# A change to a kernel

A Trainium2 kernel in Tile. Each change is traced through the code before it is run; then its result is given, and at the end why.

## The inputs

From the reference program:

~~~python
D_MODEL = 1024
BATCH = 1
SEQ = 1024
DEPTH = 1
CHUNK = 64
Q_BLOCK = 128
POOL_WINDOWS = (2, 4, 8, 16)
N_POOL_GROUPS = len(POOL_WINDOWS)
POOL_GROUP_DIM = D_MODEL // 8
POOL_DIM = N_POOL_GROUPS * POOL_GROUP_DIM
N_HEADS = 8
HEAD_DIM = D_MODEL // 16
V_HEAD_DIM = 2 * HEAD_DIM
QK_DIM = N_HEADS * 2 * HEAD_DIM
V_DIM = N_HEADS * V_HEAD_DIM
IN_DIM = POOL_DIM + 2 * QK_DIM + V_DIM
D_FF = 4 * D_MODEL
N_BRANCHES = 2
EPS = 1e-6
kernel_name = "hybrid_pool_diffattn_gated_encoder"
_drawn_inputs = setup_inputs
def setup_inputs(seed: int = 0) -> dict:
    key = jax.random.key(seed)
    ks = jax.random.split(key, 20)
    f32 = jnp.float32
    def nrm(k, shape, fan_in):
        return jax.random.normal(k, shape, f32) * (fan_in ** -0.5)
    def gain(k, shape):
        return 1.0 + 0.05 * jax.random.normal(k, shape, f32)
    return {
        "x": jax.random.normal(ks[0], (BATCH, SEQ, D_MODEL), f32),
        "g_mix": gain(ks[1], (DEPTH, D_MODEL)),
        "w_in": nrm(ks[2], (DEPTH, D_MODEL, IN_DIM), D_MODEL),
        "w_pool_grp": nrm(ks[3], (DEPTH, N_POOL_GROUPS, POOL_GROUP_DIM, POOL_GROUP_DIM), POOL_GROUP_DIM),
        "pool_scale": gain(ks[4], (DEPTH, POOL_DIM)),
        "g_q": gain(ks[5], (DEPTH, HEAD_DIM)),
        "g_k": gain(ks[6], (DEPTH, HEAD_DIM)),
        "lambda_qk": 0.1 * jax.random.normal(ks[7], (DEPTH, 4, HEAD_DIM), f32),
        "g_sub": gain(ks[8], (DEPTH, V_HEAD_DIM)),
        "w_branch_pool": nrm(ks[9], (DEPTH, POOL_DIM, D_MODEL), POOL_DIM),
        "w_branch_attn": nrm(ks[10], (DEPTH, V_DIM, D_MODEL), V_DIM),
        "w_gate": nrm(ks[11], (DEPTH, D_MODEL, N_BRANCHES * D_MODEL), D_MODEL),
        "b_gate": 0.01 * jax.random.normal(ks[12], (DEPTH, N_BRANCHES * D_MODEL), f32),
        "w_out": nrm(ks[13], (DEPTH, D_MODEL, D_MODEL), D_MODEL),
        "g_ffn": gain(ks[14], (DEPTH, D_MODEL)),
        "w_up": nrm(ks[15], (DEPTH, D_MODEL, D_FF), D_MODEL),
        "w_down": nrm(ks[16], (DEPTH, D_FF, D_MODEL), D_FF),
    }
def setup_inputs(seed=0):
    import zlib
    import numpy as np
    out = dict(_drawn_inputs(seed))
    spreads = {}
    factors = {'pool_scale': 2.671, 'g_q': 2.828, 'g_k': 2.782, 'g_sub': 2.739, 'b_gate': 8.0}
    for name, (base, spread) in spreads.items():
        noise = np.random.default_rng([zlib.crc32(name.encode()), seed]).standard_normal(out[name].shape)
        drawn = base * np.exp(spread * noise) if base else spread * noise
        out[name] = __import__('jax').numpy.asarray(drawn.astype(out[name].dtype))
    for name, factor in factors.items():
        out[name] = (out[name] * factor).astype(out[name].dtype)
    return out
~~~

## The kernel

This version passes the check below. Parts that the changes do not touch are left out, as marked.

~~~python
from contextlib import ExitStack, contextmanager
import concourse.bass as bass
import concourse.tile as tile
from concourse import mybir
from concourse.masks import make_identity
from concourse._compat import with_exitstack
F32 = mybir.dt.float32
F32R = mybir.dt.float32r
I32 = mybir.dt.int32
AF = mybir.ActivationFunctionType
ALU = mybir.AluOpType
AX = mybir.AxisListType
PSUM = bass.MemoryType.PSUM
DRAM = bass.MemoryType.DRAM
P = 128
S = 1024
D = 1024
NT = S // P
NK = D // P
H = 8
HD = 64
POOLD = 512
WINDOWS = (2, 4, 8, 16)
EPS = 1e-6
MASKED = 1.0e30
BIG = 3.0e38
LAMBDA_INIT = 0.2
N_U, N_W, N_RAW, N_V = 10, 8, 2, 6
N_FW, N_FR, N_GO, N_FO = 4, 4, 3, 2
N_Q, N_QN = 2, 2
N_Z, N_F, N_S, N_T = 2, 1, 2, 2
N_YU = 5
N_QKVW = 8 * H
N_AHEAD_B, N_AHEAD_A = 5, 3
PREP_AT = (10,14,18,22)
START = "x0 g w0 w1 w2u w3u x1 n0 c s0p s1 x2 s2p s3 x3 p"
NX = [-2, -1, 0, 0, 0, 1, 2, 3]
LX = [-2, -2, -2, -2, 0, 0, 1, 1]
FU = 170
N_SC = 8
N_GP = 1
FIRST_ACT = (
# ... lines 43 to 45 left out
FIRST_DVE = (
# ... lines 47 to 49 left out
FIRST_PE = "z00 tr10"
G_DIST, G_COLS = 1, 2
ON_DVE = "5674"
PACE, FILL = (2, 66), 48
N_OWN = 48
O = "B1 C2 H6 D3 R7 E4 F5 W-2 A0"
ORDER = [(w[0], int(w[1:])) for w in O.split()]
G_FIRST = 3
LATE = 700
# ... lines 59 to 81 left out
):
# ... lines 83 to 87 left out
    const = ctx.enter_context(tc.tile_pool(name="const", bufs=1))
    units = ctx.enter_context(tc.tile_pool(name="units", bufs=1))
    dram = ctx.enter_context(tc.tile_pool(name="dram", bufs=1, space=DRAM))
    mix = ctx.enter_context(ExitStack())
    hp0 = [mix.enter_context(tc.tile_pool(name=f"hp0{i}", bufs=4)) for i in "ab"]
    hp1 = [mix.enter_context(tc.tile_pool(name=f"hp1{i}", bufs=4)) for i in "ab"]
    rpool = mix.enter_context(tc.tile_pool(name="rpool", bufs=N_RAW))
    fp = mix.enter_context(tc.tile_pool(name="fp", bufs=1))
    hd = mix.enter_context(ExitStack())
    wpools = [hd.enter_context(tc.tile_pool(name="wq", bufs=N_W))]
    fos = hd.enter_context(ExitStack())
    fop = fos.enter_context(tc.tile_pool(name="fop", bufs=N_FO))
    attn = mix.enter_context(ExitStack())
    up = attn.enter_context(tc.tile_pool(name="up", bufs=N_U, side="right"))
    ph = attn.enter_context(ExitStack())
    sq_pool = ph.enter_context(tc.tile_pool(name="sq", bufs=1, side="right"))
    sp = ph.enter_context(tc.tile_pool(name="sp", bufs=1, side="right"))
    fqs = attn.enter_context(ExitStack())
    fq = fqs.enter_context(tc.tile_pool(name="fq", bufs=1, side="right"))
    ps_z = mix.enter_context(tc.tile_pool(name="ps_z", bufs=N_Z, space=PSUM))
    ps_f = mix.enter_context(tc.tile_pool(name="ps_f", bufs=N_F, space=PSUM))
    hcount = [0, 0]
    def htile(shape, dt, name, th):
        hcount[th] += 1
        return (hp1 if th else hp0)[(hcount[th] - 1) // 4 % 2].tile(shape, dt, tag="H", name=name)
    def ut(shape, dt, name):
        return up.tile(shape, dt, tag="U", name=name)
    def raw(shape, name):
        return rpool.tile(shape, F32, tag="raw", name=name)
    def f(ap):
        return ap.bitcast(F32)
    marks = {}
    def split(hi, lo, src, lo_eng=None, key=None):
        a = nc.scalar.copy(hi, src)
        b = (lo_eng or nc.vector).tensor_tensor(lo, src, f(hi), op=ALU.subtract)
        if key:
            marks[key + "h"], marks[key + "l"] = a.ins, b.ins
        return b
    def queue_behind(ins, first):
        tc.add_manual_dep(
            ins, first.name,
            mybir.DependencyInfo(mybir.DependencyClass.NoSync, mybir.DependencyReason.DATA),
            reason="issue order",
        )
    def in_turn(keys):
        keys = keys.split()
        for a, b in zip(keys, keys[1:]):
            queue_behind(marks[b], marks[a])
    def mm3(ps, lhs_hi, lhs_lo, rhs_hi, rhs_lo, first, last, more=False):
        kw = {"skip_group_check": True} if more else {}
        nc.tensor.matmul(ps, lhs_hi, rhs_hi, start=first, stop=False, **kw)
        nc.tensor.matmul(ps, lhs_hi, rhs_lo, start=False, stop=False, **kw)
        return nc.tensor.matmul(ps, lhs_lo, rhs_hi, start=False, stop=last, **kw).ins
    def wt(shape, name):
        return wpools[-1].tile(shape, F32R, tag="W", name=name)
    def fw_tile(shape, name):
        return fp.tile(shape, F32R, tag="fw", name=name, bufs=N_FW)
    def fo_tile(name):
        return fop.tile([P, 576], F32, tag="fo", name=name)
    def go_tile(name):
        return fp.tile([P, 512], F32, tag="go", name=name, bufs=N_GO)
    def fr_tile(shape, name):
        return fp.tile(shape, F32, tag="fr", name=name, bufs=N_FR)
    def fu_tile(name):
        return fq.tile([P, S], F32, tag="fu", name=name)
    def load_cols2(src, c0, name, tile_fn):
        rw = raw([P, 4, 2 * P], f"r{name}")
        nc.sync.dma_start(rw, src[0 : 4 * P, c0 : c0 + 2 * P].rearrange("(kk p) c -> p kk c", p=P))
        ws = []
        for j in range(2):
            w = tile_fn([P, 2, 4, P], f"w{name}_{j}")
            split(w[:, 0], w[:, 1], rw[:, :, j * P : (j + 1) * P], nc.gpsimd)
            ws.append([w])
        return ws
    def load_rows(src, r0, c0, name, tile_fn):
        rw = raw([P, 2, 512], f"r{name}")
        nc.sync.dma_start(rw, src[r0 : r0 + 2 * P, c0 : c0 + 512].rearrange("(kk p) c -> p kk c", p=P))
        ws = []
        for j in range(2):
            w = tile_fn([P, 2, 512], f"w{name}_{j}")
            split(w[:, 0], w[:, 1], rw[:, j, :])
            ws.append(w)
        return ws
    def proj_T(ps, ws, rhs, th, nk=NK):
        for k in range(nk):
            w = ws[k // 4]
            r_hi, r_lo = rhs(k, th)
            mm3(ps, w[:, 0, k % 4, :], w[:, 1, k % 4, :], r_hi, r_lo, k == 0, k == nk - 1)
        return ps
    def split_halves(rw, name, tile_fn):
        ts = []
        for th in range(2):
            t = tile_fn([P, 2, 512], F32R, f"{name}_{th}", th)
            split(t[:, 0, :], t[:, 1, :], rw[:, th * 512 : (th + 1) * 512])
            ts.append(t)
        return ts
    def load_split(src, r0, name, tile_fn):
        rw = raw([P, S], f"r{name}")
        loaded[name] = nc.sync.dma_start(rw, src[r0 : r0 + P, :]).ins
        return split_halves(rw, name, tile_fn)
    def y_scaled(d, rbs):
        rw = wpools[-1].tile([P, S], F32, tag="W", name=f"ry{d}")
        nc.sync.dma_start(rw, y_dram[d * P : (d + 1) * P, :])
        n = S // len(rbs)
        for i, rb in enumerate(rbs):
            js = slice(i * n, (i + 1) * n)
            nc.sync.dma_start(rb, r_dram[d][js].partition_broadcast(P))
            nc.vector.scalar_tensor_tensor(rw[:, js], rw[:, js], gs, rb, op0=ALU.mult, op1=ALU.mult)
        return rw
    def pair(t):
        return t[:, 0, :], t[:, 1, :]
    def branch_pool(d, ws, ps_fn):
        gs_ = [gate_half(d, th) for th in range(2)]
        for th in range(2):
            ps = proj_T(ps_fn(f"bp{d}_{th}"), ws, lambda k, th: pair(ypT[k][th]), th, nk=4)
            nc.vector.tensor_tensor(mp[d, th], ps, gs_[th], op=ALU.mult)
    identf = units.tile([P, P], F32, name="identf")
    make_identity(nc, identf)
    mhalf = const.tile([P, NT], F32, name="mhalf")
    nc.gpsimd.memset(mhalf, -0.5)
    ones = units.tile([P, P], F32R, name="ones")
    nc.gpsimd.memset(f(ones), 1.0)
    inv = const.tile([P, 16], F32, name="inv")
    for i in range(16):
        nc.gpsimd.memset(inv[:, i : i + 1], 1.0 / (i + 1))
    cols = const.tile([P, 24], F32, name="cols")
    gs = const.tile([P, 1], F32, name="gs")
    zero = const.tile([P, 1], F32, name="zero")
    y_dram = dram.tile([D, S], F32, name="y_dram")
    r_dram = dram.tile([H, S], F32, name="r_dram")
    p_dram = dram.tile([POOLD, S], F32, name="p_dram")
    g_dram = dram.tile([NK, P, 4, 512], F32, name="g_dram")
    s_dram = dram.tile([NK, 3, P, 4, P], F32, name="s_dram")
    yd = dram.tile([S, D], F32, name="yd")
    def rsq(dst, ss, n, c):
        first = nc.vector.tensor_scalar(dst, ss, c, EPS, op0=ALU.mult, op1=ALU.add).ins
        nc.gpsimd.tensor_tensor(dst, dst, mhalf[:, :n], op=ALU.pow)
        return first
    def norm_transpose(xt, gb, t, dst, hn, small, banks, halves=False):
        th, c0 = t // 4, (t % 4) * P
        ss = small.tile([P, 1], F32, tag="ss", name=f"ss{t}", bufs=2)
        rs = small.tile([P, 1], F32, tag="rs", name=f"rs{t}", bufs=2)
        if halves:
            s1 = small.tile([P, 1], F32, tag="ss1", name=f"ss1{t}")
# ... lines 232 to 241 left out
        for j in range(2):
# ... lines 243 to 247 left out
            ps = trp.tile([P, 512], F32, tag=trtag, name=f"hps{t}_{j}")
# ... lines 249 to 253 left out
            for i in range(2):
                kp = 2 * j + i
                src = ps[:, i * 256 : (i + 1) * 256].rearrange("p (a b) -> p a b", a=2)
                split(
                    dst[kp, th, 0][:, :, c0 : c0 + P], dst[kp, th, 1][:, :, c0 : c0 + P], src, key=f"T{t}{kp}"
                )
    def alloc_T(tile_fn, prefix, th):
        return {
            (kp, th, hl): tile_fn([P, 2, 512], F32R, f"{prefix}{kp}_{th}_{hl}", th)
            for kp in range(NK // 2)
            for hl in range(2)
        }
    with ExitStack() as pps:
        ps_s = pps.enter_context(tc.tile_pool(name="ps_s", bufs=N_S, space=PSUM))
        ps_o = pps.enter_context(tc.tile_pool(name="ps_o", bufs=1, space=PSUM))
        ps_t = pps.enter_context(tc.tile_pool(name="ps_t", bufs=N_T, space=PSUM))
        def s1(shape, dt, name, tag, bufs=1):
            return sq_pool.tile(shape, dt, tag=tag, name=name, bufs=bufs)
        xs, x_loads = {}, []
        def utf(shape, name):
            return ut(shape, F32, name)
        def kv_tiles(h):
            K = [ut([P, 2, 512], F32R, f"K{h}_{i}") for i in range(2)]
            V = [ut([P, 4, 2, P], F32R, f"V{h}_{i}") for i in range(2)]
            KV[h] = (K, V)
        def load_x(t):
            xs[t] = ut([P, D], F32, f"x{t}")
            for c in range(0, D, 512 if t == 0 else D):
                e = c + 512 if t == 0 else D
                x_loads.append(nc.sync.dma_start(xs[t][:, c:e], x[t * P : (t + 1) * P, c:e]).ins)
# ... lines 284 to 286 left out
        def load_w(h, kp, raw_fn=raw):
            rw = raw_fn([P, 2, 384], f"rqkv{h}_{kp}")
            for i in range(2):
                marks[f"lw{h}{2 * kp + i}"] = nc.sync.dma_start(
                    rw[:, i, :].rearrange("p (s c) -> p s c", s=3),
                    w_qkv[:, 2 * kp + i, :, h * P : (h + 1) * P],
                ).ins
            raws[h, kp] = rw
        def norm_x(t):
            if t % 4 == 0:
                hT.update(alloc_T(htile, "hT", t // 4))
            if FU >> t & 1:
                hn = fu_tile(f"hn{t}")
            else:
                hn = ut([P, D], F32, f"hn{t}")
            banks = [(ps_t, "tr"), (ps_s, "sc")][: 2 if t < N_SC else 1]
            gb = g_ps if t < N_GP else [gmb[:, 0:512], gmb[:, 512:D]]
            norm_transpose(xs.pop(t), gb, t, hT, hn, sp, banks, t == 0)
        def split_w(h, kp, eng):
            rw = raws.pop((h, kp))
            for i in range(2):
                w = wt([P, 2, 384], f"wqkv{h}_{2 * kp + i}")
                split(w[:, 0, :], w[:, 1, :], rw[:, i, :], eng, "" if h else f"w{2 * kp + i}")
                Wh.setdefault(h, []).append(w)
        KV = {}
        hT = {}
        for w in START.split():
# ... lines 314 to 324 left out
            elif w[0] == "p":
                gqk = sp.tile([P, 2, HD], F32, name="gqk")
# ... lines 327 to 333 left out
            elif w[0] == "g":
# ... lines 335 to 338 left out
                g_ps = [pool.tile([P, 512], F32, tag=tag, name=f"g_ps{tag}") for pool, tag in banks]
                for j, ps in enumerate(g_ps):
                    nc.tensor.matmul(ps, f(ones)[0:1, :], g_row[0:1, j * 512 : (j + 1) * 512], start=True, stop=True)
        rows = sp.tile([32, P], F32, name="rows")
# ... lines 343 to 348 left out
        def distances():
            di = ut([P, S], I32, "di")
            nc.gpsimd.iota(di, pattern=[[-1, S]], base=S - P, channel_multiplier=1)
            nc.scalar.activation(dist, di, AF.Abs)
            nc.gpsimd.memset(dist[0:64, S - 64 : S], MASKED)
        def columns():
            cols_ps = ps_t.tile([P, 512], F32, tag="tr", name="cols_ps")
            nc.tensor.transpose(cols_ps[:, 0:32], rows, identf[0:32, 0:32])
            nc.vector.tensor_copy(cols, cols_ps[:, 0:24])
            nc.vector.tensor_scalar(gs, cols[:, 20:21], 1.0 - LAMBDA_INIT, None, op0=ALU.mult)
        def small_params():
            marks["gg"] = nc.vector.scalar_tensor_tensor(
                gg, gqk[:, 0, :], HD ** -0.5, gqk[:, 1, :], op0=ALU.mult, op1=ALU.mult
            ).ins
            marks["lp"] = nc.vector.tensor_tensor(lp, lqk[:, 0:4:2, :], lqk[:, 1:4:2, :], op=ALU.mult).ins
            marks["ls"] = nc.vector.tensor_reduce(ls, lp, axis=AX.X, op=ALU.add).ins
            marks["lx"] = nc.scalar.activation(ls, ls, AF.Exp).ins
            marks["nl"] = nc.vector.scalar_tensor_tensor(
                nlam, ls[:, 1:2], -LAMBDA_INIT, ls[:, 0:1], op0=ALU.add, op1=ALU.subtract
            ).ins
        sq = sp.tile([P, 4, HD + 1], F32, name="sq")
        nc.gpsimd.memset(sq[:, :, HD : HD + 1], EPS)
        gg = sp.tile([P, HD], F32, name="gg")
        lp = sp.tile([P, 2, HD], F32, name="lp")
        ls = sp.tile([P, 2], F32, name="ls")
        nlam = sp.tile([P, 1], F32, name="nlam")
# ... lines 375 to 377 left out
        SS = {}
        gghs = {}
        def head_start(h):
            gghs[h] = sp.tile([P, HD], F32, tag="ggh", name=f"ggh{h}", bufs=2)
            nc.gpsimd.tensor_scalar(gghs[h], gg, -(2.0 ** (h + 1)), None, op0=ALU.mult)
            kv_tiles(h)
            Zs[h] = sp.tile([P, 2, NT], F32, tag="Z", name=f"Z{h}", bufs=2)
            SS[h] = sp.tile([P, NT], F32, tag="SS", name=f"SS{h}", bufs=2)
        def stage_qkv(h, t):
            th, c0 = t // 4, (t % 4) * P
            z = ps_z.tile([P, 512], F32, tag="z", name=f"z{h}_{t}")
            st[h, t] = {"z": z}
            for k in range(NK):
                l_hi = hT[k // 2, th, 0][:, k % 2, c0 : c0 + P]
                l_lo = hT[k // 2, th, 1][:, k % 2, c0 : c0 + P]
                w = Wh[h][k]
                marks[f"z{h}{t}"] = mm3(z[:, 0:384], l_hi, l_lo, w[:, 0, :], w[:, 1, :], k == 0, k == NK - 1)
                yield
        def stage_prep(h, t):
# ... lines 397 to 399 left out
            ms = sp.tile([P, 4], F32, tag="ms", name=f"ms{h}_{t}", bufs=3)
# ... lines 401 to 419 left out
        def stage_qkT(h, t):
            th, c0 = t // 4, (t % 4) * P
            K, qn = KV[h][0][th], st[h, t]["qn"]
            tr = ps_t.tile([P, 512], F32, tag="tr", name=f"tk{h}_{t}")
# ... lines 424 to 427 left out
            Q = s1([P, 2, 2, P], F32R, f"Q{h}_{t}", "Q", N_Q)
# ... lines 429 to 438 left out
        def stage_scores(h, t):
            K, Q = KV[h][0], st[h, t]["Q"]
# ... lines 441 to 446 left out
            nm = sp.tile([P, 2, 2], F32, tag="nm", name=f"nm{h}_{t}", bufs=3)
            Z = Zs[h]
            o0 = S - P - P * t
            for i in range(2):
                last = None
                for c in range(0, n, 512):
                    w = min(512, n - c)
                    sc = ps_s.tile([P, 512], F32, tag="sc", name=f"sc{h}_{t}_{i}_{c}")
# ... lines 455 to 475 left out
            cf = sp.tile([P, 1], F32, tag="cf", name=f"cf{h}_{t}", bufs=3)
# ... lines 477 to 485 left out
        def new_AT(h, p):
            ATs[h, p] = [ut([P, 2, 2, 256], F32R, f"AT{h}_{p}_{j}") for j in range(p + 1)]
        def stage_aT(h, t):
# ... lines 489 to 493 left out
            for j in range((t + 4) // 4):
                nb = min(4, t + 1 - 4 * j)
                ta = ps_t.tile([P, 512], F32, tag="tr", name=f"ta{h}_{t}_{j}")
# ... lines 497 to 508 left out
        def stage_pv(h, p):
            V, rooms = KV[h][1], ATs.pop((h, p))
            po = ps_o.tile([P, 512], F32, tag="o", name=f"po{h}_{p}")
# ... lines 512 to 535 left out
        def stage_ssq(h, p):
            po, oq, oqs = st.pop((h, p, "o"))
            nc.tensor.matmul(po[:, 256:512], ones, oqs[:, 0, :], start=True, stop=False)
            nc.tensor.matmul(po[:, 256:512], ones, oqs[:, 1, :], start=False, stop=True)
            for i in range(2):
                nc.vector.tensor_tensor_reduce(
                    out=oq[:, i * P : (i + 1) * P], in0=po[:, 256 + i * P : 256 + (i + 1) * P], in1=identf,
                    scale=1.0, scalar=0.0, op0=ALU.mult, op1=ALU.add,
                    accum_out=SS[h][:, 2 * p + i : 2 * p + i + 1],
                )
            yield
        def stage_norm(h):
            rz = sp.tile([P, NT], F32, tag="rz", name=f"rz{h}")
            r = sp.tile([P, NT], F32, tag="r", name=f"r{h}")
# ... lines 550 to 555 left out
            tr = ps_t.tile([P, 512], F32, tag="tr", name=f"trr{h}")
            nc.tensor.transpose(tr[0:NT, 0:P], r, identf)
            rT = sp.tile([NT, P], F32, tag="rT", name=f"rT{h}")
# ... lines 559 to 563 left out
        N = H * NT
# ... lines 565 to 588 left out
        for g in range(-2, N + 8):
            for t in range(4, NT):
                if LX[t] == g:
                    load_x(t)
            for t in range(1, NT):
                if NX[t] == g:
                    norm_x(t)
# ... lines 596 to 600 left out
            for tok in ORDER:
                if tok not in gens:
                    i = g - tok[1]
                    gens[tok] = stage(tok[0], i) if 0 <= i < N else iter(())
                here = tc.cur_priority
                if tok[0] in "HR" and i == N - 1:
                    tc.cur_priority += LATE
                next(gens[tok], None)
                if tc.cur_priority > here + LATE // 2:
                    tc.cur_priority -= LATE
# ... lines 611 to 615 left out
    def fill_w(src, c0, name):
        ws = []
        for j in range(2):
            rw = fr_tile([P, 4, P], f"fr{name}_{j}")
            nc.sync.dma_start(rw, block(src, c0, j))
            ws.append(digits(rw, f"fw{name}_{j}"))
        return ws
    def block(src, c0, j):
        return src[j * 512 : (j + 1) * 512, c0 : c0 + P].rearrange("(kk p) c -> p kk c", p=P)
    def digits(rw, name, eng=nc.gpsimd):
        w = fw_tile([P, 2, 4, P], name)
        stored["lo"] = split(w[:, 0], w[:, 1], rw, eng).ins
        return w
    nfill = [0, 0]
    done = [0.0]
    def paced(cost):
        slot = int(PACE[0] + done[0] * (PACE[1] - PACE[0]) / FILL)
        done[0] += cost
        if slot >= H * NT:
            return ExitStack()
        return tc.issue_after(marks[f"z{slot // NT}{slot % NT}"])
    def fill_bank(name):
        nfill[0] += 1
        if nfill[0] > N_OWN:
            nfill[1] += 1
            if nfill[1] % 3:
                return ps_z.tile([P, 512], F32, tag="z", name=name)
        return ps_f.tile([P, 512], F32, tag="f", name=name)
    def fill_proj(ws, th, name):
        ps = fill_bank(name)
        for k in range(NK):
            w = ws[k // 4]
            mm3(
                ps, w[:, 0, k % 4, :], w[:, 1, k % 4, :],
                hT[k // 2, th, 0][:, k % 2, :], hT[k // 2, th, 1][:, k % 2, :], k == 0, k == NK - 1,
            )
        return ps
    def pool_group(g):
        win = WINDOWS[g]
        ws = fill_w(w_in, g * P, f"pool{g}")
        rg = fr_tile([P, P], f"rgrp{g}")
        nc.sync.dma_start(rg, w_pool_grp[g])
        wg = fq.tile([P, 2, P], F32R, tag="wg", name=f"wgrp{g}")
        split(wg[:, 0, :], wg[:, 1, :], rg, nc.gpsimd)
        u = fu_tile(f"u{g}")
        for th in range(2):
# ... lines 662 to 675 left out
            if th == 0:
                e = win - 1
                nc.vector.tensor_tensor(cur[:, 0:e], cur[:, 0:e], inv[:, 0:e], op=ALU.mult)
                nc.vector.tensor_tensor(cur[:, 0:e], cur[:, 0:e], src[:, 0:e], op=ALU.subtract)
            e += n0
            nc.vector.scalar_tensor_tensor(
                cur[:, e:n], cur[:, e:n], 1.0 / win, src[:, e:n], op0=ALU.mult, op1=ALU.subtract
            )
            m = fq.tile([P, 2, 512], F32R, tag="mx", name=f"mix{g}_{th}")
            split(m[:, 0, :], m[:, 1, :], cur[:, n0:n])
            yield
            ps = fill_bank(f"yp{g}_{th}")
            mm3(ps, wg[:, 0, :], wg[:, 1, :], m[:, 0, :], m[:, 1, :], True, True)
            yp = go_tile(f"yps{g}_{th}")
            nc.scalar.activation(yp, ps, AF.Copy, scale=cols[:, 16 + g : 17 + g])
            nc.scalar.dma_start(p_dram[g * P : (g + 1) * P, th * 512 : (th + 1) * 512], yp)
    T = {}
    QUARTERS = {"11": (0, 0), "12": (0, 1), "21": (2, 0), "22": (2, 1)}
    def side(name, k):
        if name in QUARTERS:
            kp, th = QUARTERS[name]
            return tuple(hT[kp + k // 2, th, i][:, k % 2, :] for i in range(2))
        return T[name][k]
    def form(name, a, b, op):
        for k in range(4):
            hi, lo = (fr_tile([P, 512], f"t{name}{k}{i}") for i in "hl")
            (ah, al), (bh, bl) = side(a, k), side(b, k)
            nc.gpsimd.tensor_tensor(hi, f(ah), f(bh), op=op)
            nc.gpsimd.tensor_tensor(lo, f(al), f(bl), op=op)
            nc.vector.tensor_tensor(hi, hi, lo, op=ALU.add)
            if name == "T2":
                t = tuple(wt([P, 512], f"T{name}_{k}{i}") for i in "hl")
            elif name == "T4":
                t = tuple(hT[2 + k // 2, 0, i][:, k % 2, :] for i in range(2))
            else:
                t = tpools[k // 2].tile([P, 2, 512], F32R, tag="T", name=f"T{name}_{k}")
                t = t[:, 0, :], t[:, 1, :]
            split(t[0], t[1], hi)
            T.setdefault(name, []).append(t)
    SIDES_G = {
        "1": ("11", "11"), "2": ("12", "21"), "3": ("S4", "22"), "5": ("S1", "T1"),
        "6": ("S2", "T2"), "7": ("S3", "T3"), "4": ("22", "T4"),
    }
    def raw_block(p, name):
        r = fr_tile([P, 4, P], f"fr{p}_{name}")
        nc.sync.dma_start(r, block(w_gate, (2 * p + int(name[0]) - 1) * P, int(name[1]) - 1))
        return r
    def side_w(p, name):
        if name == "22":
            return raw_block(p, name)
        r = fr_tile([P, 4, P], f"fr{p}_{name}")
        nc.sync.dma_start(r, s_dram[p, "S123".index(name[1]) - 1])
        return r
    def weight_sums(p):
        a11, a12, a21, a22 = (raw_block(p, n) for n in ("11", "12", "21", "22"))
        yield a11
        yield a12
        def made(i, o, x_, y_, op):
            nc.gpsimd.tensor_tensor(o, x_, y_, op=op)
            if i is not None:
                nc.gpsimd.dma_start(s_dram[p, i], o)
        made(0, a22, a21, a22, ALU.add)
        made(2, a21, a11, a21, ALU.subtract)
        made(1, a11, a22, a11, ALU.subtract)
        made(None, a12, a12, a11, ALU.subtract)
        yield a12
    def gate_product(p, j, ps, src=None, more=False):
        a, b = SIDES_G[j]
        r = src or side_w(p, a)
        w = digits(r, f"fwg{p}_{a}", nc.vector if j in ON_DVE else nc.gpsimd)
        for k in range(4):
            hi, lo = side(b, k)
            mm3(ps, w[:, 0, k, :], w[:, 1, k, :], hi, lo, not more and k == 0, k == 3, more)
        return ps
    def part(p, slot):
        t = go_tile(f"gp{p}_{slot}")
        nc.sync.dma_start(t, g_dram[p, :, slot, :])
        return t
    def plus(p, slot, ps, src, bias, dst=None):
        dst = dst or src
        if bias is None:
            nc.vector.tensor_tensor(dst, ps, src, op=ALU.add)
        else:
            c = 2 * p + bias
            nc.vector.scalar_tensor_tensor(dst, ps, cols[:, c : c + 1], src, op0=ALU.add, op1=ALU.add)
        nc.sync.dma_start(g_dram[p, :, slot, :], dst)
    def gates():
        for p in range(NK):
            for j, r in zip("123", weight_sums(p)):
                with paced(1):
                    ps = gate_product(p, j, fill_bank(f"g{p}_{j}"), r)
                if j == "1":
                    x1 = go_tile(f"gx{p}")
                    nc.scalar.copy(x1, ps)
                    nc.scalar.dma_start(g_dram[p, :, 2, :], x1)
                else:
                    plus(p, int(j) - 2, ps, x1, 0, go_tile(f"go{p}_{j}"))
                yield
    def fifth(p):
        a, b = part(p, 1), part(p, 2)
        with paced(1):
            ps = gate_product(p, "5", fill_bank(f"g{p}_5"))
        plus(p, 1, ps, a, None)
        plus(p, 3, ps, b, 1)
    def last_products(pairs, between):
        banks = {p: fill_bank(f"g{p}_") for p in pairs}
        for n, (j, slot, bias) in enumerate((("6", 1, None), ("7", 3, None), ("4", 2, 1))):
            for p in pairs:
                src = part(p, slot)
                plus(p, slot, gate_product(p, j, banks[p], None, n > 0), src, bias)
            if between:
                between.pop(0)()
    stored = {}
    loaded = {}
    wa_dram = dram.tile([28, P, 2, 512], F32, name="wa_dram")
    ORDER_BA = [(j, kk) for j in "1267543" for kk in range(4)]
    def weight_unit(src, digits, kk, ch):
        cs = slice(ch * 256, (ch + 1) * 256)
        q = fq.tile([P, 4, 256], F32, tag="mx", name=f"wq{kk}_{ch}")
# ... lines 795 to 800 left out
        buf = fu_tile(f"wd{kk}_{ch}").rearrange("p (s h c) -> p s h c", s=2, h=2)
        def put(j, a):
            d = buf[:, nput[0] % 2]
            nput[0] += 1
            nc.scalar.copy(d[:, 0, :].bitcast(F32R), a)
            nc.vector.tensor_tensor(d[:, 1, :].bitcast(F32R), a, d[:, 0, :], op=ALU.subtract)
            nc.sync.dma_start(digits[ORDER_BA.index((j, kk))][:, :, cs], d)
        def minus(o, x_, y_):
            nc.vector.tensor_tensor(o, x_, y_, op=ALU.subtract)
        nput = [0]
        put("1", a11)
        minus(a21, a11, a21)
        put("7", a21)
        put("2", a12)
        minus(a21, a22, a21)
        put("6", a21)
        put("4", a22)
        minus(a12, a12, a21)
        put("3", a12)
        nc.vector.tensor_tensor(a11, a11, a21, op=ALU.add)
        put("5", a11)
    gate_units = gates()
    steps = [0]
    units_left = [(kk, ch) for kk in range(2) for ch in range(2)]
    def gate_step():
        more = next(gate_units, "end") != "end"
        steps[0] += 1
        if steps[0] in PREP_AT:
            prepare_weights()
        return more
    def prepare_weights():
        with tc.issue_after(stored["lo"]):
            weight_unit(w_branch_attn, wa_dram, *units_left.pop(0))
    with tc.issue_after(first_loads[-1]):
        with tc.issue_after(marks["T22h"]):
            gate_step()
        for _ in range(G_FIRST - 1):
            gate_step()
    for g in range(4):
        for _ in pool_group(g):
# ... lines 841 to 843 left out
    assert not units_left
# ... lines 845 to 847 left out
    tpools = [
        ts[0].enter_context(tc.tile_pool(name="ta", bufs=2, reuse_waits="tile")),
        ts[1].enter_context(tc.tile_pool(name="tb", bufs=2, side="right", reuse_waits="tile")),
    ]
    form("T1", "12", "11", ALU.subtract)
    for p in range(NK):
        fifth(p)
    form("T2", "22", "T1", ALU.subtract)
    forms = [lambda: form("T3", "22", "12", ALU.subtract), lambda: form("T4", "21", "T2", ALU.subtract)]
    last_products((0, 1, 2), forms)
    last_products((3, 4, 5), None)
    last_products((6, 7), None)
    for st_ in (ts[1], ph, hd):
        st_.close()
    wpools.append(mix.enter_context(tc.tile_pool(name="wl", bufs=N_W, reuse_waits="tile")))
    vpool = attn.enter_context(tc.tile_pool(name="vpool", bufs=1, side="right", reuse_waits="tile"))
    fq = attn.enter_context(tc.tile_pool(name="rf", bufs=1, side="right", reuse_waits="tile"))
    pb = mix.enter_context(tc.tile_pool(name="pb", bufs=5, space=PSUM))
    nbank = [0, 0]
    def bank(name):
        nbank[0] += 1
        i = nbank[0] % 8
        if 1 <= i <= 3:
            return (ps_f if i == 3 else ps_z).tile([P, 512], F32, tag="f" if i == 3 else "z", name=name)
        return pb.tile([P, 512], F32, tag="b", name=name)
    def ypt_tile(shape, dt, name, th):
        return htile(shape, dt, name, 0)
    def tmp(name):
        nbank[1] += 1
        return fr_tile([P, 512], name) if nbank[1] % 7 % 2 == 0 else go_tile(name)
    def gate_half(r0, th):
        gt = tmp(f"g{r0}_{th}")
        loaded[f"g{r0}_{th}"] = nc.sync.dma_start(
            gt, g_dram[r0 // 2, :, r0 % 2 * 2 + th, :]
        ).ins
        nc.scalar.activation(gt, gt, AF.Sigmoid, bias=zero)
        return gt
    def row_factors(d):
        return [fq.tile([P, S], F32, tag=("fu", "mx")[d % 2], name=f"rb{d}")]
    ws_bp = {0: load_cols2(w_branch_pool, 0, "bp0", wt)}
    yr, mp, mT = {}, {}, {}
    for d in range(NK - 2):
        yr[d] = y_scaled(d, row_factors(d))
    ypT = [load_split(p_dram, g * P, f"ypT{g}", ypt_tile) for g in range(4)]
    def ys_of(kk):
        return [yr[kk + j][:, i * 512 : (i + 1) * 512] for i, j in ((0, 0), (0, 4), (1, 0), (1, 4))]
    def first_sums(kk):
        b11, b21, b12, b22 = ys_of(kk)
        nc.vector.tensor_tensor(b12, b22, b12, op=ALU.subtract)
        nc.vector.tensor_tensor(sums[kk], b12, b11, op=ALU.add)
    def second_sums(kk):
        b11, b21, b12, b22 = ys_of(kk)
        nc.vector.tensor_tensor(b11, b22, sums[kk], op=ALU.subtract)
        nc.vector.tensor_tensor(b21, b21, sums[kk], op=ALU.subtract)
    def slabs(tiles):
        return [t[:, i, :] for t in tiles for i in range(2)]
    def up_slab(name):
        return ut([P, 2, 512], F32, name)
    def h_slab(name):
        return hp0[1].tile([P, 2, 512], F32, tag="H", name=name)
# ... lines 908 to 911 left out
    def load_wr(k):
        wr[k] = ut([P, S], F32, f"wr{k}")
        nc.sync.dma_start(wr[k], w_branch_attn[k * P : (k + 1) * P, :])
    def ws_of(kk):
        return [wr[kk + j][:, i * 512 : (i + 1) * 512] for i, j in ((0, 0), (0, 4), (1, 0), (1, 4))]
    def first_weight_sums(kk):
        a11, a12, a21, a22 = ws_of(kk)
        nc.vector.tensor_tensor(a21, a11, a21, op=ALU.subtract)
        nc.vector.tensor_tensor(s2s[kk], a22, a21, op=ALU.subtract)
    def second_weight_sums(kk):
        a11, a12, a21, a22 = ws_of(kk)
        nc.vector.tensor_tensor(a11, s2s[kk], a11, op=ALU.add)
        nc.vector.tensor_tensor(a12, a12, s2s[kk], op=ALU.subtract)
    def load_a(n):
        j, kk = ORDER_BA[n]
        wa_ba[n] = wa = first_a[n] if n < 4 else (ut if n > 23 else fw_tile_)([P, 2, 512], F32R, f"wa{n}")
        if kk < 2:
            with tc.issue_after(loaded["g7_1" if n > 3 else "g5_0"]):
                nc.sync.dma_start(f(wa), wa_dram[n])
            return
        a11, a12, a21, a22 = ws_of(kk)
        a = {"1": a11, "2": a12, "6": s2s[kk], "5": a11, "7": a21, "4": a22, "3": a12}[j]
        split(wa[:, 0, :], wa[:, 1, :], a)
        if j == "2":
            second_weight_sums(kk)
    def fw_tile_(shape, dt, name):
        return fw_tile(shape, name)
    def split_b(n):
        j, kk = ORDER_BA[n]
        b11, b21, b12, b22 = ys_of(kk)
        b = {"1": b11, "2": b21, "6": sums.get(kk), "5": b11, "7": b12, "4": b21, "3": b22}[j]
        yb_ba[n] = yb = vpool.tile([P, 2, 512], F32R, tag="B", name=f"yb{n}", bufs=6)
        split(yb[:, 0, :], yb[:, 1, :], b)
        if j == "2":
            first_sums(kk)
            second_sums(kk)
    def ba_step(banks, n):
        j, kk = ORDER_BA[n]
        wa, yb = wa_ba.pop(n), yb_ba.pop(n)
        acc = j in "6543"
        for dd in range(4):
            c = slice(dd * P, (dd + 1) * P)
            mm3(
                banks[dd], wa[:, 0, c], wa[:, 1, c], yb[:, 0, :], yb[:, 1, :],
                not acc and kk == 0, kk == 3, acc,
            )
    def gated(d, th, c, src=None):
        nc.vector.tensor_tensor(c, src or c, gate_half(NK + d, th), op=ALU.mult)
        nc.vector.tensor_tensor(c, c, mp[d, th], op=ALU.add)
    def merged(d, th, c):
        mT[d, th] = t = (hp1[1 - d // 4] if th else hp0[d // 4]).tile([P, 2, 512], F32R, tag="H", name=f"mT{d}_{th}")
        split(t[:, 0, :], t[:, 1, :], c)
    for i, (a_, th) in enumerate(((0, 0), (2, 0), (4, 1), (6, 1), (4, 0), (6, 0), (0, 1), (2, 1))):
        t = hp1[i // 4].tile([P, 2, 512], F32, tag="H", name=f"mp{a_}_{th}")
# ... lines 966 to 986 left out
    def copies(name, banks, tiles):
        kept_ba[name] = slabs(tiles)
        for c, ps in zip(kept_ba[name], banks):
            nc.scalar.copy(c, ps)
    def plus(name, banks):
        for c, ps in zip(kept_ba[name], banks):
            nc.vector.tensor_tensor(c, ps, c, op=ALU.add)
        return list(enumerate(kept_ba[name]))
# ... lines 995 to 1026 left out
    def pool_of(stack, name, bufs, space=None, side=None):
        kw = {} if space is None else {"space": space}
        return stack.enter_context(
            tc.tile_pool(name=name, bufs=bufs, reuse_waits="tile", side=side, **kw)
        )
    def add(eng, out_, a, b):
        eng.tensor_tensor(out_, a, b, op=ALU.add)
    def sub(eng, out_, a, b):
        eng.tensor_tensor(out_, a, b, op=ALU.subtract)
# ... lines 1036 to 1038 left out
    edge = ctx.enter_context(tc.tile_pool(name="edge", bufs=1, side="right"))
    nc.gpsimd.memset(edge.tile([P, 120], F32, name="edge"), 0.0)
# ... lines 1041 to 1043 left out
    py = pool_of(norms, "py", 4, side="right")
    nt = pool_of(norms, "nt", 1, side="right")
    Bq = {
        q: tuple(nb_pool.tile([P, 4, 512], F32R, tag="h", name=f"B{q}{i}") for i in "hl")
        for q in ("11", "21")
    }
    gfb = nt.tile([P, D], F32, name="gfb")
# ... lines 1051 to 1053 left out
    def out_proj(ws, t, dh):
        th, c0 = t // 4, (t % 4) * P
        cs = slice(dh * 512, (dh + 1) * 512)
        if t not in y:
            y[t] = py.tile([P, D], F32, tag="y", name=f"y{t}")
        nc.sync.dma_start(y[t][:, cs], x[t * P : (t + 1) * P, cs])
        if th:
            ps = pb.tile([P, 512], F32, tag="b", name=f"op{t}_{dh}")
# ... lines 1062 to 1071 left out
    def w_room(shape, name):
        return wpools[-1].tile(shape, F32R, tag="W", name=name)
    def h_room(shape, name):
        return hp0[1].tile(shape, F32R, tag="H", name=name)
    def w_out_half(dh, tag, rooms):
        ws = {}
        for d in (4, 6, 0, 2) if tag else (0, 2, 4, 6):
            ws[d], ws[d + 1] = load_rows(w_out, d * P, dh * 512, f"o{tag}{dh}_{d}", rooms[d // 4])
        return ws
    def b_split(q, c0, src, eng):
        hi, lo = Bq[q]
        split(hi[:, :, c0 : c0 + P], lo[:, :, c0 : c0 + P], src, eng)
    last = {}
    def norm_token(t, bank_fn):
        ss = const.tile([P, 2], F32, tag="nss", name=f"nss{t}", bufs=2)
        rs = const.tile([P, 1], F32, tag="nrs", name=f"nrs{t}", bufs=2)
# ... lines 1088 to 1110 left out
    nd = dram.tile([2, 4, P, 4, P], F32, name="nd")
    def first_half(t):
        b11, b21 = norm_token(t, lambda j, name: bank(name))
        b_split("11", t * P, b11, dve)
        b_split("21", t * P, b21, dve)
        r11, d21 = (tmp(f"{n}_{t}").rearrange("p (a b) -> p a b", a=4) for n in ("r11", "d21"))
        nc.scalar.copy(r11, b11)
        sub(dve, d21, b21, r11)
        nc.sync.dma_start(nd[0, t], r11)
        nc.sync.dma_start(nd[1, t], d21)
# ... lines 1121 to 1146 left out
    def ev(name, shape=(P, 512)):
        return e1.tile(list(shape), F32, tag="ev", name=name)
    for q in ("T2", "T1", "T3", "22", "T4"):
        Bq[q] = tuple(hpT[q].tile([P, 4, 512], F32R, tag="h", name=f"B{q}{i}") for i in "hl")
    kept_b = {}
    T1s = {}
    def second_half(t, between=None):
# ... lines 1154 to 1157 left out
        b12, b22 = norm_token(t, lambda j, name: bm.tile([P, 512], F32, tag="ZWY"[j], name=name))
# ... lines 1159 to 1189 left out
    NP = w_up.shape[1] // 256
    U_NAMES = ("11", "12", "22", "S1", "S2", "S3", "S4")
    ud = {
        (n, q): dram.tile([P, 2, 512], F32, name=f"ud{n}_{q}") for n in U_NAMES for q in range(NP // 2)
    }
    SIDES = {
# ... lines 1196 to 1198 left out
    ADDS = "673"
    def u_product(ps, j, a):
        hi, lo = Bq[SIDES[j][1]]
        for k in range(4):
            mm3(
                ps, a[:, 0, k, :], a[:, 1, k, :], hi[:, k, :], lo[:, k, :],
                j not in ADDS and k == 0, k == 3, j in ADDS,
            )
    def a_op(p, name, src, eng):
        a = (pw1 if name == "11" else pw).tile([P, 2, 4, P], F32R, tag="op", name=f"A{name}_{p}")
        last[f"A{name}_{p}"] = split(a[:, 0], a[:, 1], src, eng).ins
        return a
    def up_pair(p):
        cols_p = w_up[:, p * 2 * P : (p + 1) * 2 * P].rearrange("(kk p) (i c) -> i p kk c", p=P, i=2)
        def load(i, pool_):
            r = pool_.tile([P, NK, P], F32, tag="rw", name=f"wu{p}_{i}")
            nc.sync.dma_start(r, cols_p[i])
            return {f"{i + 1}{j + 1}": r[:, 4 * j : 4 * j + 4, :] for j in range(2)}
        A = load(0, pr1)
        X = bx.tile([P, 512], F32, tag="X", name=f"X{p}", bufs=4)
        Y = (bm if p % 2 else bx).tile([P, 512], F32, tag="Y", name=f"Y{p}")
# ... lines 1220 to 1223 left out
        C = {}
        def finish(q, ps, part):
            r = ev(f"u{q}_{p}")
            last[f"u{q}_{p}"] = dve.tensor_tensor(r, ps, part, op=ALU.add).ins
            nc.scalar.activation(r, r, AF.Relu)
            nc.scalar.activation(r, r, AF.Square)
            C[q] = r
        def store(name, src, queue=nc.sync):
            queue.dma_start(ud[name, p // 2][:, p % 2, :], src)
# ... lines 1233 to 1237 left out
        S1, S2, S3, S4 = (
            (e2 if p % 3 or i > 2 else es).tile([P, 4, P], F32, tag="sm", name=f"s{i}_{p}")
# ... lines 1240 to 1247 left out
        Z = zp.tile([P, 512], F32, tag=zt, name=f"Z{p}", bufs=zb)
# ... lines 1249 to 1258 left out
        W = bm.tile([P, 512], F32, tag="W", name=f"W{p}")
# ... lines 1260 to 1283 left out
    AHEAD = 4
    body = [now, now]
    def first_pairs():
        here, tc.cur_priority = tc.cur_priority, now
        next(pairs[0])
        next(pairs[0])
        body[0] = tc.cur_priority
        tc.cur_priority += 40
        next(pairs[1])
        body[1] = tc.cur_priority
        tc.cur_priority = here
        return last["x1"], last["u11_1"]
# ... lines 1296 to 1313 left out
    for _ in pairs[0]:
# ... lines 1315 to 1324 left out
        for _ in pairs[p]:
# ... lines 1326 to 1338 left out
    NQ = NP // 2
    T1s, T2s = {}, {}
    def kept(tag, q):
        return pd.tile([P, 2, 512], F32, tag=tag, name=f"{tag}_{q}", bufs=NQ)
    def keep(name):
        return pd.tile([P, 512], F32, tag="kp", name=name, bufs=12)
    def quarter(j, q, ab, dh):
        nraw[1] += j not in "1t"
        first = q % 4 < 2 if j == "1" else j != "t" and nraw[1] % 3 == 0
        r = prws[0 if first else 1].tile([P, 2, 512], F32, tag="rw", name=f"wd{j}_{q}_{ab}{dh}")
        nc.sync.dma_start(r, wd[ab, :, q, :, dh * 512 : (dh + 1) * 512])
        return r
# ... lines 1351 to 1369 left out
        b21 = quarter(j, q, 1, 0)
        sub(dve, b21, b21, T2s[q])
        return b21
    b11 = {}
    def t1_made(q):
        b12 = quarter("t", q, 0, 1)
        T1s[q] = kept("T1", q)
        sub(dve, T1s[q], b12, b11.pop(q))
    def operands(j, q):
        nraw[0] += 1
        ur = purs[nraw[0] > 2 and nraw[0] % 2].tile([P, 2, 512], F32, tag="ur", name=f"ur{j}_{q}")
        nc.sync.dma_start(ur, ud[SIDES[j][0], q])
        out_ = []
        for n, src, pool_ in (("u", ur, puo), ("w", second(j, q), pwo)):
            hi, lo = (pool_.tile([P, 2, 512], F32R, tag="op", name=f"{n}{j}_{q}{x}") for x in "hl")
            split(hi, lo, src, dve)
            out_ += [hi, lo]
        return out_
    ends = NQ - 1, NQ - 3
    def d_step(banks, j, q, ops, ts):
        uh, ul, wh, wl = ops
        for i in range(2):
            for t in ts:
                c = slice(t * P, (t + 1) * P)
                mm3(
                    banks[t], uh[:, i, c], ul[:, i, c], wh[:, i, :], wl[:, i, :],
                    j not in ADDS and q == 0 and i == 0, q == ends[(j, t) == ("4", 3)] and i == 1, j in ADDS,
                )
    def operands_behind(j, q):
        if (j, q) != ("1", 3):
            return operands(j, q)
        with tc.issue_after(last[f"u12_{NP - 1}"]):
            return operands(j, q)
    def last_step(ps, j, q, ops, half):
        uh, ul, wh, wl = ops
        c, cs = slice(3 * P, 4 * P), slice(half * 256, half * 256 + 256)
        for i in range(2):
            mm3(
                ps, uh[:, i, c], ul[:, i, c], wh[:, i, cs], wl[:, i, cs],
                half == 1 and q == NQ - 2 and i == 0, q == NQ - 1 and i == 1, half == 0,
            )
    def d_product(banks, j, final=None, early={}):
        for q in range(NQ - 2 if final else NQ):
            d_step(banks, j, q, early.get(q) or operands_behind(j, q), range(4))
# ... lines 1414 to 1426 left out
    def residual(name, t, dh):
        r = pd.tile([P, 512], F32, tag="yr", name=f"{name}{t}{dh}", bufs=3)
        nc.sync.dma_start(r, yd[t * P : (t + 1) * P, dh * 512 : (dh + 1) * 512])
        return r
    def with_residual(banks, name, th, dh):
        got = []
        for t in range(4):
            k = keep(f"{name}{t}")
            add(dve, k, banks[t], residual(name, 4 * th + t, dh))
            got.append(k)
        return got
    def finish_out(banks, parts, th, dh, rest=None):
        for t in range(4):
            add(dve, parts[t], banks[t], parts[t])
            r0 = (4 * th + t) * P
            c0 = dh * 512
            if rest is None or t < 3:
                nc.sync.dma_start(out[r0 : r0 + P, c0 : c0 + 512], parts[t])
                continue
            nc.sync.dma_start(out[r0 : r0 + P, c0 : c0 + 256], parts[t][:, 0:256])
            add(dve, parts[t][:, 256:512], rest[:, 256:512], parts[t][:, 256:512])
            nc.sync.dma_start(out[r0 : r0 + P, c0 + 256 : c0 + 512], parts[t][:, 256:512])
    def four(tag):
        return [bd.tile([P, 512], F32, tag=tag, name=f"D{tag}{t}", bufs=4) for t in range(4)]
# ... lines 1451 to 1458 left out
    DX = four("a")
    d_product(DX, "1", early=early)
    x1 = with_residual(DX, "x1y", 0, 0)
    DY = four("b")
# ... lines 1463 to 1466 left out
    DZ = four("b")
# ... lines 1468 to 1474 left out
    DV = four("a")
    rest = bd.tile([P, 512], F32, tag="b", name="Drest", bufs=4)
    d_product(DV, "4", rest)
    finish_out(DV, U3, 1, 0, rest)
_INS = [
# ... lines 1480 to 1482 left out
_OUTS = [((1, 1024, 1024), "float32")]
def kernel(**inputs):
# ... lines 1485 to 1491 left out
    for name in _INS:
        a = _np.ascontiguousarray(inputs[name])
        arrays[f"in_{name}_dram"] = a
        args.append(nc.dram_tensor(f"in_{name}_dram", a.shape, _mybir.dt.from_np(a.dtype), kind="ExternalInput").ap())
    for i, (shape, dtype) in enumerate(_OUTS):
        dt = _mybir.dt.from_np(_np.dtype(dtype))
        args.append(nc.dram_tensor(f"out_{i}_dram", shape, dt, kind="ExternalOutput").ap())
# ... lines 1499 to 1504 left out
~~~

## The check

Each version is built for the chip and then run in the instruction-level simulator with its race detector on. The run must end, and the outputs must be finite and agree with the reference within bounds. A version can fail by a data race, a semaphore race, a deadlock, NaN or inf, wrong values, a read of memory that it has not written, or a refusal by the build. The simulator fills memory that was never written with NaN and refuses most reads of bytes that still belong to an earlier tile. Tile gives a tile its slot at its first write; tiles of one tag take their slots in the order in which the code first writes them, while other ready work may be reordered; a deadlock over slots is found when the kernel is built.

## Change 1, to the kernel above

~~~diff
--- before.py
+++ after.py
@@ -32,7 +32,7 @@
 N_YU = 5
 N_QKVW = 8 * H
 N_AHEAD_B, N_AHEAD_A = 5, 3
-PREP_AT = (10,14,18,22)
+PREP_AT = (3, 6, 9, 12)
 START = "x0 g w0 w1 w2u w3u x1 n0 c s0p s1 x2 s2p s3 x3 p"
 NX = [-2, -1, 0, 0, 0, 1, 2, 3]
 LX = [-2, -2, -2, -2, 0, 0, 1, 1]
@@ -51,10 +51,11 @@
 G_DIST, G_COLS = 1, 2
 ON_DVE = "5674"
 PACE, FILL = (2, 66), 48
+FORM_AT = 12, 15, 18, 21
 N_OWN = 48
 O = "B1 C2 H6 D3 R7 E4 F5 W-2 A0"
 ORDER = [(w[0], int(w[1:])) for w in O.split()]
-G_FIRST = 3
+G_FIRST = 12
 LATE = 700
 N_OP, N_E1, N_E2, N_R1, N_R2 = 8, 11, 6, 4, 3
 @with_exitstack
@@ -217,6 +218,7 @@
     r_dram = dram.tile([H, S], F32, name="r_dram")
     p_dram = dram.tile([POOLD, S], F32, name="p_dram")
     g_dram = dram.tile([NK, P, 4, 512], F32, name="g_dram")
+    t_dram = dram.tile([4, 4, P, 2, 512], F32, name="t_dram")
     s_dram = dram.tile([NK, 3, P, 4, P], F32, name="s_dram")
     yd = dram.tile([S, D], F32, name="yd")
     def rsq(dst, ss, n, c):
@@ -631,7 +633,7 @@
     def paced(cost):
         slot = int(PACE[0] + done[0] * (PACE[1] - PACE[0]) / FILL)
         done[0] += cost
-        if slot >= H * NT:
+        if not 0 <= slot < H * NT:
             return ExitStack()
         return tc.issue_after(marks[f"z{slot // NT}{slot % NT}"])
     def fill_bank(name):
@@ -696,21 +698,46 @@
             kp, th = QUARTERS[name]
             return tuple(hT[kp + k // 2, th, i][:, k % 2, :] for i in range(2))
         return T[name][k]
-    def form(name, a, b, op):
+    def form(k):
+        def put(name, src):
+            t = fw_tile([P, 2, 512], f"T{name}_{k}")
+            split(t[:, 0, :], t[:, 1, :], src)
+            nc.sync.dma_start(t_dram["1234".index(name), k], f(t))
+        def sub_p(o, x_, y_):
+            nc.gpsimd.tensor_tensor(o, x_, y_, op=ALU.subtract)
+        def add_d(o, x_, y_):
+            nc.vector.tensor_tensor(o, x_, y_, op=ALU.add)
+        (b11, c11), (b12, c12), (b21, c21), (b22, c22) = (
+            tuple(f(i) for i in side(q, k)) for q in ("11", "12", "21", "22")
+        )
+        ta, tb = (fr_tile([P, 512], f"t{i}{k}") for i in "ab")
+        sub_p(ta, b22, b12)
+        sub_p(tb, c22, c12)
+        add_d(ta, ta, tb)
+        put("3", ta)
+        nc.gpsimd.tensor_tensor(tb, ta, b11, op=ALU.add)
+        add_d(tb, tb, c11)
+        put("2", tb)
+        tc_, td = (fr_tile([P, 512], f"t{i}{k}") for i in "cd")
+        sub_p(tc_, b21, tb)
+        add_d(tc_, tc_, c21)
+        put("4", tc_)
+        td2 = tb
+        sub_p(td, b12, b11)
+        sub_p(td2, c12, c11)
+        add_d(td, td, td2)
+        put("1", td)
+    def place(name):
         for k in range(4):
-            hi, lo = (fr_tile([P, 512], f"t{name}{k}{i}") for i in "hl")
-            (ah, al), (bh, bl) = side(a, k), side(b, k)
-            nc.gpsimd.tensor_tensor(hi, f(ah), f(bh), op=op)
-            nc.gpsimd.tensor_tensor(lo, f(al), f(bl), op=op)
-            nc.vector.tensor_tensor(hi, hi, lo, op=ALU.add)
             if name == "T2":
                 t = tuple(wt([P, 512], f"T{name}_{k}{i}") for i in "hl")
-            elif name == "T4":
-                t = tuple(hT[2 + k // 2, 0, i][:, k % 2, :] for i in range(2))
+            elif name in ("T1", "T3"):
+                r = tpools[k // 2].tile([P, 2, 512], F32R, tag="T", name=f"T{name}_{k}")
+                t = r[:, 0, :], r[:, 1, :]
             else:
-                t = tpools[k // 2].tile([P, 2, 512], F32R, tag="T", name=f"T{name}_{k}")
-                t = t[:, 0, :], t[:, 1, :]
-            split(t[0], t[1], hi)
+                t = tuple(hT[k // 2, 1, i][:, k % 2, :] for i in range(2))
+            for i in range(2):
+                nc.sync.dma_start(f(t[i]), t_dram["1234".index(name[1]), k, :, i, :])
             T.setdefault(name, []).append(t)
     SIDES_G = {
         "1": ("11", "11"), "2": ("12", "21"), "3": ("S4", "22"), "5": ("S1", "T1"),
@@ -821,12 +848,15 @@
         put("5", a11)
     gate_units = gates()
     steps = [0]
+    form_steps = list(range(4))
     units_left = [(kk, ch) for kk in range(2) for ch in range(2)]
     def gate_step():
         more = next(gate_units, "end") != "end"
         steps[0] += 1
         if steps[0] in PREP_AT:
             prepare_weights()
+        if steps[0] in FORM_AT:
+            form(form_steps.pop(0))
         return more
     def prepare_weights():
         with tc.issue_after(stored["lo"]):
@@ -841,7 +871,7 @@
             gate_step()
     while gate_step():
         pass
-    assert not units_left
+    assert not units_left and not form_steps
     fqs.close()
     fos.close()
     ts = [hd.enter_context(ExitStack()), attn.enter_context(ExitStack())]
@@ -849,11 +879,11 @@
         ts[0].enter_context(tc.tile_pool(name="ta", bufs=2, reuse_waits="tile")),
         ts[1].enter_context(tc.tile_pool(name="tb", bufs=2, side="right", reuse_waits="tile")),
     ]
-    form("T1", "12", "11", ALU.subtract)
+    place("T1")
     for p in range(NK):
         fifth(p)
-    form("T2", "22", "T1", ALU.subtract)
-    forms = [lambda: form("T3", "22", "12", ALU.subtract), lambda: form("T4", "21", "T2", ALU.subtract)]
+    place("T2")
+    forms = [lambda: place("T3"), lambda: place("T4")]
     last_products((0, 1, 2), forms)
     last_products((3, 4, 5), None)
     last_products((6, 7), None)
@@ -886,9 +916,9 @@
         return [fq.tile([P, S], F32, tag=("fu", "mx")[d % 2], name=f"rb{d}")]
     ws_bp = {0: load_cols2(w_branch_pool, 0, "bp0", wt)}
     yr, mp, mT = {}, {}, {}
+    ypT = [load_split(p_dram, g * P, f"ypT{g}", ypt_tile) for g in range(4)]
     for d in range(NK - 2):
         yr[d] = y_scaled(d, row_factors(d))
-    ypT = [load_split(p_dram, g * P, f"ypT{g}", ypt_tile) for g in range(4)]
     def ys_of(kk):
         return [yr[kk + j][:, i * 512 : (i + 1) * 512] for i, j in ((0, 0), (0, 4), (1, 0), (1, 4))]
     def first_sums(kk):
~~~

### Trace

1. The diff, hunk by hunk.
   - `PREP_AT` becomes (3, 6, 9, 12), moving the four `weight_unit` calls (tags `mx`, `fu`, DRAM `wa_dram`).
   - `FORM_AT` is new, and `G_FIRST` goes from 3 to 12.
   - `t_dram` [4, 4, P, 2, 512] F32 is new in DRAM.
   - `paced` gains a lower bound.
   - `form(k)` now computes all four sums for one k, in tags `fr` and `fw`, and stores them to `t_dram`. `place(name)` loads them into `wt`, `tpools` or `hT`.
   - `form_steps` is new, `gate_step` calls `form`, and the assertion covers both lists.
   - `place` replaces the old `form` calls.
   - The `ypT` loads move ahead of the `y_scaled` loop.

2. Step counts. `gates()` yields three times for each of 8 p, so 24 steps. PREP values 3, 6, 9, 12 pop `units_left` four times; FORM values 12, 15, 18, 21 pop `form_steps` as 0, 1, 2, 3. `while gate_step()` drains the generator, so all are reached however many steps the omitted pool loop takes. The assertion holds.

3. Does `form` see the right algebra? The old sums are T1 = 12-11, T2 = 22-T1, T3 = 22-12, T4 = 21-T2.
   - `ta` = (b22-b12)+(c22-c12) = T3.
   - `tb` = ta+b11+c11 = 22-12+11 = T2.
   - `tc_` = b21-tb+c21 = T4.
   - `td` = (b12-b11)+(c12-c11) = T1.
   - `td2 = tb` is overwritten only after `put("2", tb)` and `sub_p(tc_, b21, tb)` have been traced. Those are earlier reads of a tracked tile, so the write waits for them. Values agree up to fp32 rounding.

4. Index match between store and load. `put` writes `t_dram["1234".index(name), k]`, [P, 2, 512], from `f(t)` of the same shape. `place` reads `t_dram["1234".index(name[1]), k, :, i, :]`, [P, 512], so "T3" gives index 2, the same as `put("3")`. With k = 0..3 and four names, all 16 blocks are written before `place("T1")`, because the last `form` is traced at step 21. `t_dram` is a Tile DRAM tile, so each read gets a wait on the writer's DMA. The Trainium skill's page on DMA says that one queue does not order a dependent DMA and that the completion semaphore does; that tracked dependency supplies it.

5. Are the operands legal? Pool operations take `fr` tiles and `f(...)` views of `hT`, all SBUF F32. `add_d` runs on Vector in SBUF, all at partition 0. No PSUM operand appears on Pool, which the skill's PSUM page forbids. `place` writes F32 bits through `f(t[i])` into F32R tiles, with no cast. The bits were rounded to F32R by `split` before storage. `nc.sync.dma_start(f(wa), wa_dram[n])` has the same form and also feeds `mm3`. Legal.

6. `fr` slots (4). Does `form` meet `weight_sums` holding four raw tiles? `a11, a12, a21, a22` live from the j="1" step to the j="3" step. Steps 12, 15, 18, 21 are multiples of 3, so product 3 has been traced, with its `digits` read of `a12`. None is live across the call. `form` uses `ta`, `tb`, `tc_`, `td`: four at most. In `pool_group` the printed `fr` tiles (`fr{name}_{j}`, `rg`) are read by a split at once; lines 662 to 675 are omitted. The printed part closes.

7. `fw` slots (4). `pool_group` keeps its two `ws` tiles over yields, leaving two. `form` writes four more, each read only by its lo split and its own DMA to `t_dram`, then released. Slots come from a free pool, so two suffice for four in turn. Could a slot be held by a gate digit whose matmul waits for `form`? `gate_product` 1, 2, 3 read `hT` quarters and `w`, never `T`, and `paced` edges point back at attention marks. No cycle.

8. `fu` and `mx`, one slot each. `u{g}` is live across yields and `m` is written before a yield and read after. With all PREP steps at or below 12 and `G_FIRST` = 12, the units are traced before `pool_group(0)`, so they never fall inside a group. Of the earlier `fu` users, hn1, hn3, hn5, hn7 are traced before in the main loop. `weight_unit` is partly omitted; its printed reads are of `w_branch_attn`, a kernel input. Both of its `issue_after` targets are traced earlier: `stored["lo"]`, set by step 1, and `first_loads[-1]`. No forward edge is created.

9. `place` targets. T2: eight `wt` tiles of 2 KiB in eight `W` slots, as many as before. T1: two tiles in each of `ta` and `tb`, bufs 2. T3 needs those slots again; its placement follows product 6 on (0, 1, 2), while T1's last reader is `fifth(7)`, traced earlier. The slots can free.

10. T4 is the suspicious one: it now overwrites `hT[k // 2, 1, i]`, quarter "12", where it used to overwrite "21". Who still reads "12"?
   - `SIDES_G` right-hand sides are 11, 21, 22, T1, T2, T3, T4; "12" there appears only as a weight block name for product 2.
   - `form` and `fill_proj` read "12", all traced before.
   - QKV for th=1 is also earlier.
   
   For k=0..3 the targets are kp 0,0,1,1 with sub-slab 0,1,0,1, for both digits: distinct. T4 is placed after product 7 on (0, 1, 2) and first read by product 4. Later products 6 and 7 use T2 and T3. The rewrite is tracked as WAR on the same live tile. Closed.

11. Slot consequences of that move. `hT` kp 0,1 of th 1 lives in `hp1[0]`, which `mp` reuses with `hp1[i // 4]` for i = 0..3. Those writes now wait for product 4 on (6, 7), which precedes them and needs no `mp`. `ypT` takes eight tiles from `hp0` a then b (count 9 to 16), formerly quarters 11 and 21, whose last readers are earlier. No cycle.

12. The `ypT` move. `load_split` uses `raw`, `H` and `loaded`; `y_scaled` uses `W`, `fu`, `mx`. No tag is shared, so no first-write order inside a tag changes. `p_dram` is written in `pool_group`, finished by then.

13. `paced`: `slot` starts at 2 and grows, so the new bound never fires; `PACE` and the number of costs stay, so every mark key exists. Twelve early gates reach slot int(2 + 11·64/48) = 16, so key `z20`, which exists.

14. Space: no new SBUF or PSUM pool or larger tile appears; `t_dram` is 8 MiB of DRAM. Names `T1_0` and so on are made in different pools under separate slots.

15. Weighing. No fault was found. The riskiest new access is T4's DMA into quarter "12"; `SIDES_G` closes it, since no later product streams "12", and Tile orders it behind earlier readers. What remains is `fr`/`fw` slot pressure with partly unseen `pool_group` lines, where the multiples of 3 in `FORM_AT` leave no raw weights held. The forecast is a pass.

Verdict before the run: it passes the check (chance of passing: 84 in 100).

### Result

The version passed the check.

## Why change 1 passed

A near version deadlocked:

~~~text
DeadlockException: Deadlock detected!
Tile fr7_22_7668 (needed by I-7669, InstDMACopy from kernel.py::750) is waiting for a slot of tag 'fr' of pool 'fp' (bufs=4); all of that tag's slots are held by fr7_11_7662, fr7_12_7664, fr7_21_7666, tb3_7615.
Tile TT3_0_8059 (needed by I-8060, InstDMACopy from kernel.py::742) is waiting for a slot of tag 'T' of pool 'ta' (bufs=2); all of that tag's slots are held by TT1_0_7757, TT1_1_7760.
Tile rypT2_8566 (needed by I-8567, InstDMACopy from kernel.py::187) is waiting for a slot of tag 'raw' of pool 'rpool' (bufs=2); all of that tag's slots are held by rbp0_8542, rypT1_8558.
[cut]
~~~

From that version to this one:

~~~diff
--- before.py
+++ after.py
@@ -52,5 +52,5 @@
 ON_DVE = "5674"
 PACE, FILL = (2, 66), 48
-FORM_AT = 10, 11, 13, 14, 16, 18, 20, 22
+FORM_AT = 12, 15, 18, 21
 N_OWN = 48
 O = "B1 C2 H6 D3 R7 E4 F5 W-2 A0"
@@ -719,5 +719,4 @@
         add_d(tb, tb, c11)
         put("2", tb)
-        yield
         tc_, td = (fr_tile([P, 512], f"t{i}{k}") for i in "cd")
         sub_p(tc_, b21, tb)
@@ -729,5 +728,4 @@
         add_d(td, td, td2)
         put("1", td)
-        yield
     def place(name):
         for k in range(4):
@@ -851,5 +849,5 @@
     gate_units = gates()
     steps = [0]
-    form_steps = (None for k in range(4) for _ in form(k))
+    form_steps = list(range(4))
     units_left = [(kk, ch) for kk in range(2) for ch in range(2)]
     def gate_step():
@@ -859,5 +857,5 @@
             prepare_weights()
         if steps[0] in FORM_AT:
-            next(form_steps, None)
+            form(form_steps.pop(0))
         return more
     def prepare_weights():
@@ -874,5 +872,5 @@
     while gate_step():
         pass
-    assert not units_left and next(form_steps, 0) == 0
+    assert not units_left and not form_steps
     fqs.close()
     fos.close()
~~~

The tightest place is tag `fr`, with `N_FR` = 4 slots. `weight_sums(p)` writes four raw blocks at its first step and reads the last of them only in the `made` calls of its third. `form(k)` itself uses four: `ta`, `tb`, `tc_`, `td`.

In the near version a `yield` followed `put("2", tb)`, so `tb` stayed live for `sub_p(tc_, b21, tb)`. Gates take three steps per p. With `FORM_AT = 10, 11, 13, 14, 16, 18, 20, 22`, only the last pair, 20 and 22, straddles the start of a p: p = 7 begins at step 22, and `gate_step` advances the gates before `form`. Five tiles then want four slots. The message says so: `fr7_22_7668` (I-7669) waits while `fr7_11_7662`, `fr7_12_7664`, `fr7_21_7666` and `tb3_7615` hold them. `tb3` is freed only after work that first writes `tc_`, which comes behind `fr7_22` in the tag; the `made` calls need `a22`. The `TT3_0_8059` and `rypT2_8566` lines are likely downstream.

Now `form(form_steps.pop(0))` runs whole at 12, 15, 18, 21, after the third product and all `made` calls, and is fully traced before the next `weight_sums`. The rule comes from the stated Tile behaviour, first writes of a tag in code order, and from the message.

The trace in hindsight. One side remark in step 14 is false: `form` names its tiles `T1_0` and so on, while `place` names them `TT1_0`, as the message shows, so the names do not coincide at all; nothing rests on it. Step 6 decided it: `FORM_AT` values are multiples of 3, and neither side's `fr` tiles stay live across the other. It tested raw tiles live at `form`; the near failure was the mirror, `tb` live when the raw tiles arrive, which the whole call also excludes. Step 15 ranks the T4 load into quarter "12" as riskiest and `fr`/`fw` pressure as what remains; the near run shows `fr` was the tight one. Steps 6 to 8 leaned on partly unseen `pool_group` and `weight_unit` lines; the pass settles that their slots cause no build deadlock, and that the check met no wrong values or races from the T4 move. Behaviour on a chip is not run.

To carry over. When work is interleaved by generator steps over a shared tag, count the tiles live across each `yield` plus those the next producer writes before any is freed, at every step where a new group starts, against `bufs`; a count above `bufs` deadlocks when every held tile is freed only after work that needs the waiting tile or first writes one that comes behind it in the tag.
